# A change to a kernel

A Trainium2 kernel in raw Bass. Each change is traced through the code before it is run; then its result is given, and at the end why.

## The inputs

From the reference program:

~~~python
D_MODEL = 1024
BATCH = 1
SEQ = 256
DEPTH = 2
GRID_W = 64
CTX_LEN = 256
EPS = 1e-6
POOL_WINDOWS = (2, 4, 8, 16)
POOL_GROUP = 64
POOL_WIDTH = POOL_GROUP * len(POOL_WINDOWS)
MLA_HEADS = 8
MLA_NOPE = 64
MLA_ROPE = 32
MLA_QK = MLA_NOPE + MLA_ROPE
MLA_V = 64
MLA_Q_RANK = 384
MLA_KV_RANK = 256
MLA_WIDTH = MLA_HEADS * MLA_V
MLA_SCALE = MLA_QK ** -0.5
ROPE_BASE = 10000.0
Q_BLOCK = 128
ML_HEADS = 4
ML_DK = 64
ML_DV = 64
ML_WIDTH = ML_HEADS * ML_DV
ML_CHUNK = 64
NEG_INIT = -1e30
MIX_WIDTH = POOL_WIDTH + MLA_WIDTH + ML_WIDTH
IN_SIZES = (POOL_WIDTH, MLA_Q_RANK, MLA_KV_RANK, MLA_ROPE, ML_WIDTH, ML_WIDTH, ML_WIDTH, ML_WIDTH, 4 * ML_HEADS)
IN_WIDTH = 1968
PEER_HEADS = 8
PEER_KEYS = 128
PEER_EXPERTS = PEER_KEYS * PEER_KEYS
PEER_DKEY = 256
PEER_TOPK = 16
PEER_BLOCK = 128
kernel_name = "hybrid_pool_mla_mlstm_peer_dit"
_drawn_inputs = setup_inputs
def setup_inputs(seed: int = 0) -> dict:
    key = jax.random.key(seed)
    ks = jax.random.split(key, 32)
    nrm = lambda k, shape, s: jax.random.normal(k, shape, jnp.float32) * s
    D = D_MODEL
    i_bias = nrm(ks[20], (DEPTH, 2, ML_HEADS), 0.1)
    f_bias = 3.0 + nrm(ks[21], (DEPTH, 2, ML_HEADS), 0.5)
    gate_bias = jnp.stack([i_bias[:, 0], f_bias[:, 0], i_bias[:, 1], f_bias[:, 1]], axis=1).reshape(DEPTH, 4 * ML_HEADS)
    return {
        "x": nrm(ks[0], (BATCH, SEQ, D), 1.0),
        "c": nrm(ks[1], (BATCH, D), 1.0),
        "ctx": nrm(ks[2], (BATCH, CTX_LEN, D), 1.0),
        "c_ctx": nrm(ks[3], (D,), 1.0),
        "norm1_gain": 1.0 + nrm(ks[4], (DEPTH, D), 0.1),
        "norm2_gain": 1.0 + nrm(ks[5], (DEPTH, D), 0.1),
        "w_ada": nrm(ks[6], (DEPTH, D, 6 * D), 0.5 * D ** -0.5),
        "b_ada": nrm(ks[7], (DEPTH, 6 * D), 0.02),
        "w_in": nrm(ks[8], (DEPTH, D, IN_WIDTH), D ** -0.5),
        "pool_w": nrm(ks[9], (DEPTH, len(POOL_WINDOWS), POOL_GROUP, POOL_GROUP), POOL_GROUP ** -0.5),
        "pool_scale": 1.0 + nrm(ks[10], (DEPTH, POOL_WIDTH), 0.1),
        "mla_q_norm": 1.0 + nrm(ks[11], (DEPTH, MLA_Q_RANK), 0.1),
        "mla_kv_norm": 1.0 + nrm(ks[12], (DEPTH, MLA_KV_RANK), 0.1),
        "w_uq": nrm(ks[13], (DEPTH, MLA_Q_RANK, MLA_HEADS * MLA_QK), MLA_Q_RANK ** -0.5),
        "w_ukv": nrm(ks[14], (DEPTH, MLA_KV_RANK, MLA_HEADS * (MLA_NOPE + MLA_V)), MLA_KV_RANK ** -0.5),
        "q_norm": 1.0 + nrm(ks[15], (DEPTH, MLA_QK), 0.1),
        "k_norm": 1.0 + nrm(ks[16], (DEPTH, MLA_QK), 0.1),
        "ml_gate_bias": gate_bias,
        "ml_out_norm": 1.0 + nrm(ks[17], (DEPTH, ML_HEADS, ML_DV), 0.1),
        "w_out": nrm(ks[18], (DEPTH, MIX_WIDTH, D), MIX_WIDTH ** -0.5),
        "peer_wq": nrm(ks[19], (DEPTH, D, PEER_HEADS * PEER_DKEY), D ** -0.5),
        "peer_subkeys": nrm(ks[22], (DEPTH, PEER_HEADS, 2, PEER_KEYS, PEER_DKEY // 2), (PEER_DKEY // 2) ** -0.5),
        "peer_u": nrm(ks[23], (DEPTH, PEER_EXPERTS, D), D ** -0.5),
        "peer_v": nrm(ks[24], (DEPTH, PEER_EXPERTS, D), 1.0),
    }
def setup_inputs(seed=0):
    import zlib
    import numpy as np
    out = dict(_drawn_inputs(seed))
    spreads = {}
    factors = {'mla_q_norm': 3.724, 'q_norm': 3.897, 'k_norm': 3.409}
    for name, (base, spread) in spreads.items():
        noise = np.random.default_rng([zlib.crc32(name.encode()), seed]).standard_normal(out[name].shape)
        drawn = base * np.exp(spread * noise) if base else spread * noise
        out[name] = jnp.asarray(drawn.astype(out[name].dtype))
    for name, factor in factors.items():
        out[name] = (out[name] * factor).astype(out[name].dtype)
    return out
~~~

## The kernel

This version passes the check below. Parts that the changes do not touch are left out, as marked.

~~~python
from collections import namedtuple
from contextlib import ExitStack
import numpy as np
import concourse.bass as bass
from concourse import mybir
ALU = mybir.AluOpType
ACT = mybir.ActivationFunctionType
AX = mybir.AxisListType
F32 = mybir.dt.float32
I32 = mybir.dt.int32
U32 = mybir.dt.uint32
P = 128
D = 1024
KC = D // P
SEQ = 256
CTX = 256
COLS = SEQ + CTX
DEPTH = 2
# ... lines 19 to 34 left out
HALF = P // 2
WT = 256
BIG = KC * WT
ADA_TILES = 6 * D // WT
# ... lines 39 to 44 stand in the diff
OUT_TILES = D // WT
UQ_COLS = 3 * 384
LAYER_TILES = ADA_TILES + IN_TILES + OUT_TILES + 1
FAST = 7
# ... lines 49 to 82 left out
def rest_at(n):
    return 13 + 2.85 * n
def parts(p):
    return ((0,), (1,)) if alone(p) else ((0, 1),)
def span(ts):
    return slice(P * ts[0], P * ts[-1] + P)
# ... lines 89 to 104 left out
FIRST, HELD = 4, 8
# ... lines 106 to 125 left out
        at = BEHIND_AT + 203
# ... lines 127 to 139 left out
        at = BEHIND_AT + 180
# ... lines 141 to 151 left out
        use = min((u for u in uses(e, out_places) if u[2] <= m < u[3]), key=lambda u: last.get(u, -1))
# ... lines 153 to 164 left out
PB_ADA, PB_G1, PB_G2, PB_PS, PB_QN, PB_KVN, PB_GI, PB_GF = 0, 48, 56, 64, 66, 69, 71, 72
PB_QG, PB_KG, PB_ML = 73, 73 + QK, 73 + 2 * QK
PB = PB_ML + MH * MD
C_ID, C_ONE = 0, 128
C_MASK = 256
C_INV = C_MASK + DIRS * 384
C_COS = C_INV + 2 * 256
C_SIN = C_COS + 32
# ... lines 173 to 179 stand in the diff
        at = BASE[p]
        uses = []
        for t in range(IN_TILES):
            own = [n for n, g in enumerate(groups(p)) if g[2] == t]
# ... lines 184 to 194 left out
    fast = [(0, "ada", j, j - 20, j - 20) for j in range(ADA_FIRST)]
    fast += [(0, "rest", n, rest_at(n), rest_at(n)) for n in range(REST)]
# ... lines 197 to 237 left out
        at = next(part, None)
# ... lines 239 to 243 left out
        at = next(head[2], None)
# ... lines 245 to 250 left out
    for at in part:
# ... lines 252 to 255 left out
        self.at = next(part, None)
# ... lines 257 to 261 left out
        self.sem = ctx.enter_context(nc.semaphore(name))
        self.counts = counts
        self.starts = [sum(counts[:n]) for n in range(len(counts))]
    def at(self, phase, n):
        assert 0 < n <= self.counts[phase]
        return self.starts[phase] + n
def build(nc, x_in, c_in, par_in, con_in, w_in, wq_in, uq_in, pw_in, uv_tabs, out):
    with ExitStack() as ctx:
        def sb(name, shape, dt=F32):
            return ctx.enter_context(nc.sbuf_tensor(name, shape, dt))
        def sem(name):
            return ctx.enter_context(nc.semaphore(name))
        def signal(name, *counts):
            return Signal(ctx, nc, name, counts)
        bank = [ctx.enter_context(nc.psum_tensor(f"bank{i}", [P, 512], F32)) for i in range(6)]
        acc = ctx.enter_context(nc.psum_tensor("bank67", [P, 1024], F32))
        bank += [acc[:, 0:512], acc[:, 512:1024]]
        b_query, b_aside = bank[5], bank[4]
        xT = sb("xT", [P, KC, COLS])
        hT = sb("hT", [P, 2, KC, SEQ])
# ... lines 282 to 288 stand in the diff
        rms = sb("rms", [P, SEQ])
        gcol = sb("gcol", [P, 2, 4, 8])
        gst = sb("gst", [P, 4])[0:8]
        rowss = sb("rowss", [P, 3, 8])
        mden = sb("mden", [P, 3, 16])
        asm = sb("asm", [P, 2, 4])
        fast = sb("fast", [P, FAST, BIG])
        back = sb("back", [P, BACK, BIG])
        qring = sb("qring", [P, 2, KC + 1, P])
        hrow = sb("hrow", [P, 3, D])
        diag = sb("diag", [P, DIAGS, HALF])
        keysA = sb("keysA", [P, 2, 2, 2, PKEYS])
        keysB = sb("keysB", [P, 4, 2, 2, PKEYS])
        cand = sb("cand", [P, 896])
        s2 = sb("s2", [P, 256])
        pq = sb("pq", [P, 2, SEQ])
        yrow = sb("yrow", [P, D])
        topv = sb("topv", [P, 2, 2, PTOP])
        topiu = sb("topiu", [P, 2, 2, PTOP], U32)
        bi = sb("bi", [P, PTOP], U32)
        araw = sb("araw", [P, 2, QUAD])
        gact = sb("gact", [P, QUAD])
        coef = sb("coef", [P, QUAD])
        bv = sb("bv", [P, 2, QUAD])
        wts = sb("wts", [P, 2, QUAD])
        idx = sb("idx", [P, 2, QUAD], I32)
# ... lines 315 to 320 stand in the diff
        def part(off, a, b=None, c=None):
            if b is None:
                return mix[:, off:off + a]
# ... lines 324 to 356 left out
        ident = con[:, C_ID:C_ID + P]
        ones = con[:, C_ONE:C_ONE + P]
        ones8 = con[0:8, C_ONE:C_ONE + 1].to_broadcast([8, SEQ])
        masks = con[:, C_MASK:C_MASK + DIRS * 384].rearrange("p (e j) -> p e j", e=2)
        inv = con[:, C_INV:C_INV + 512].rearrange("p (c j) -> p c j", c=2)
# ... lines 362 to 368 stand in the diff
        def slot(e, m):
            region, place = RINGS[e][m][0]
            if region == "fast":
# ... lines 372 to 376 left out
            return hT[:, 1, :, :].rearrange("p k c -> p (k c)")
# ... lines 378 to 381 left out
        def own_h(p):
            return hT[:, PHASES[p][1], :, :]
        def cols(p):
            s = PHASES[p][1]
            return slice(s * SEQ, (s + 1) * SEQ)
        def tile_cols(p, t):
            o = PHASES[p][1] * SEQ + t * P
            return slice(o, o + P)
        def own_cols(p, j):
            ts = parts(p)[j]
            o = PHASES[p][1] * SEQ
            return slice(o + P * ts[0], o + P * ts[-1] + P)
# ... lines 394 to 406 left out
        back_landed = [sem(f"back_landed{i}") for i in range(BACK)]
        query_landed = [sem(f"query_landed{i}") for i in range(8)]
        places = sorted({entry[0] for table in RINGS for entry in table})
# ... lines 410 to 418 stand in the diff
        norms = [3 + n if n else 2 for n in ends]
        squares_ = [13 + KC * n if n else 10 for n in ends]
        chans = [KC + KC * n for n in ends]
# ... lines 422 to 426 left out
        sq_ready, sq_used = signal("sq_ready", *squares_), signal("sq_used", *squares_)
        ms_ready, rt_ready = signal("ms_ready", *norms), signal("rt_ready", *norms)
        hx_ready, h_ready = signal("hx_ready", *chans), signal("h_ready", *chans)
        in_mm, in_evac = signal("in_mm", *ng), signal("in_evac", *ng)
        pad_done = signal("pad_done", 1, 1, 1, 1)
        lnf_ready, gm_ready = signal("lnf_ready", 1, 1, 1, 1), signal("gm_ready", 1, 1, 1, 1)
        em_ready = signal("em_ready", *when(1))
        zr_mm, zr_evac = signal("zr_mm", 1, 1, 1, 1), signal("zr_evac", 1, 1, 1, 1)
        gt_mm, gc_ready = signal("gt_mm", 1, 1, 1, 1), signal("gc_ready", 1, 1, 1, 1)
        zn_ready = signal("zn_ready", *[5 if w else 2 for w in full])
        pool_ready, pool_mm, pool_out = signal("pool_ready", *when(1)), signal("pool_mm", *when(1)), signal("pool_out", *when(1))
        st_mm, marg_ready, mE_ready = signal("st_mm", *when(MH)), signal("marg_ready", *when(MH)), signal("mE_ready", *when(MH))
        mP_ready, sc_mem = signal("mP_ready", *when(2 * MH)), signal("sc_mem", *when(MH))
        num_mm, num_evac = signal("num_mm", *when(MH)), signal("num_evac", *when(MH))
        hq_ready, hsq_ready, hss_ready, hrt_ready = (signal(n, *when(1)) for n in ("hq_ready", "hsq_ready", "hss_ready", "hrt_ready"))
        ml_ready, mt_mm, mt_evac = signal("ml_ready", *when(1)), signal("mt_mm", *when(1)), signal("mt_evac", *when(1))
        qk_mm, row_evac = signal("qk_mm", *ni2), signal("row_evac", *ni2)
        row_ready, rss_ready, rsq_ready, rown_ready = (signal(n, *ni) for n in ("row_ready", "rss_ready", "rsq_ready", "rown_ready"))
        tr_mm, tr_evac = signal("tr_mm", *ni2), signal("tr_evac", *ni2)
        sc_mm, smax, e_done, p_ready = (signal(n, *when(16)) for n in ("sc_mm", "smax", "e_done", "p_ready"))
        pt_mm, pt_ready, pv_mm = (signal(n, *when(16)) for n in ("pt_mm", "pt_ready", "pv_mm"))
        attn_out = signal("attn_out", *when(8))
        out_mm, x_mid = signal("out_mm", *[KC * n for n in ends]), signal("x_mid", *[KC * n for n in ends])
# ... lines 450 to 452 left out
        pq_mm, pq_ready, psc_mm, keys_ready = (signal(n, *[len(asks) for asks in ASKS]) for n in ("pq_mm", "pq_ready", "psc_mm", "keys_ready"))
        top_done, idx_ready = signal("top_done", *each(PH)), signal("idx_ready", *each(PH))
        hr_mm, hr_ready = signal("hr_mm", *each(4)), signal("hr_ready", *each(4))
        sub_ready, ex_ready, w_ready = (signal(n, *each(QUADS)) for n in ("sub_ready", "ex_ready", "w_ready"))
        dotted, diag_ready, v_used = (signal(n, *each(SLOTS)) for n in ("dotted", "diag_ready", "v_used"))
        y_ready, yt_mm, x_part = signal("y_ready", *each(1)), signal("yt_mm", *each(2)), signal("x_part", *each(2))
# ... lines 459 to 485 left out
        def spent(p, kind, n):
            if kind == "ada":
                return ada_mm, ada_mm.at(0, n + 1)
            if kind == "rest":
                return rest_mm, rest_mm.at(0, n + 1)
# ... lines 491 to 508 left out
        def _(sp):
            def load(dst, kind, p, n, landed_):
                if kind == "uq":
                    sp.dma_start(dst[:, 0:UQ_COLS], uq_in[2 * PHASES[p][0] + n]).then_inc(landed_, 16)
                else:
                    sp.dma_start(dst, weight_rows(p, kind, n)).then_inc(landed_, 16)
            sp.dma_start(cT, c_in).then_inc(c_loaded, 16)
            sp.dma_start(con[:, :], con_in).then_inc(con_loaded, 16)
# ... lines 517 to 556 left out
        def _(g):
            def gather(e, m):
                Q, n = divmod(m, QUAD)
# ... lines 560 to 573 left out
        def _(a):
            steps = [0]
            def link(ins):
                steps[0] += 1
                ins.then_inc(act_step, 1)
                a.wait_ge(act_step, steps[0])
            def square(p, n, src, cs=slice(0, SEQ)):
                if n >= 2:
                    a.wait_ge(sq_used.sem, sq_used.at(p, n - 1))
                a.activation(sq[:, n % 2, cs], src, ACT.Square).then_inc(sq_ready.sem, 1)
            def root(p, n, cs=slice(0, SEQ)):
# ... lines 585 to 604 stand in the diff
                a.wait_ge(hx_ready.sem, hx_ready.at(p, which * KC + k + 1))
                h = own_h(p)[:, k, cs]
                a.activation(h, h, ACT.Identity, scale=A[:, l, k, s:s + 1],
                             bias=modT[:, l, shift + k, s:s + 1]).then_inc(h_ready.sem, 1)
# ... lines 609 to 623 left out
            def projected(p):
                l, s, whole = PHASES[p]
                kT, vr, mk, v1 = own(p)
                for g, (name, n, t) in enumerate(groups(p)):
                    yield in_at(g) + 3
                    a.wait_ge(in_mm.sem, in_mm.at(p, g + 1))
                    src = bank[g % 2]
                    if name == "gate":
                        a.activation(gi, src[0:8, 0:SEQ], ACT.Identity, bias=par[0:8, l, PB_GI:PB_GI + 1])
                        a.activation(gf, src[32:40, 0:SEQ], ACT.Identity, bias=par[0:8, l, PB_GF:PB_GF + 1])
                        ins = a.activation(zkc[64:64 + ROPE, :], src[64:64 + ROPE, 0:SEQ], ACT.Copy)
                    if name == "zkv":
                        ins = a.activation(zkvT[:, n, :], src[:, 0:SEQ], ACT.Copy)
                    if name == "mk":
                        ins = a.activation(mk[:, n, :], src[:, 0:SEQ], ACT.Copy)
                    if name == "pool":
                        if n == 0:
                            a.wait_ge(pad_done.sem, pad_done.at(p, 1))
                        ins = a.activation(pu[:, n, PAD:PAD + SEQ], src[:, 0:SEQ], ACT.Copy)
                    if name == "zq":
                        ins = a.activation(zqT[:, n, :], src[:, 0:SEQ], ACT.Copy)
                    if name == "v":
                        ins = a.activation(v1[:, n, :, 0:MD], src[:, 0:WT].rearrange("p (h d) -> p h d", h=MH), ACT.Copy)
                    if name == "mq":
                        ins = a.activation(mqT[:, n, :], src[:, 0:SEQ], ACT.Copy, scale=MD ** -0.5)
                    if name == "o":
                        ins = a.activation(osig[:, n, :], src[:, 0:WT], ACT.Sigmoid)
                    ins.then_inc(in_evac.sem, 1)
            def gates(p):
# ... lines 653 to 660 left out
                a.activation(zkr, bank[2][:, 0:2 * ROPE].rearrange("p (t r) -> p t r", t=2), ACT.Copy).then_inc(zr_evac.sem, 1)
# ... lines 662 to 668 left out
                a.activation(gcol[:, 0:nq, 2 * s:2 * s + 2, :], bank[2][:, 0:nq * 16].rearrange("p (q t r) -> p q t r", q=nq, t=2),
                             ACT.Copy).then_inc(gc_ready.sem, 1)
# ... lines 671 to 713 left out
            def numbers(p):
                for h in range(MH):
                    yield TIMES[p].ml + TIMES[p].ml_step * h + TIMES[p].num + 2
                    a.wait_ge(num_mm.sem, num_mm.at(p, h + 1))
                    a.activation(numS[:, :, :, h, :], memory_banks(p)[3][:, 0:260].rearrange("p (q e d) -> p q e d", q=2, e=2),
                                 ACT.Copy).then_inc(num_evac.sem, 1)
# ... lines 720 to 727 left out
                a.activation(own_h(p)[:, 6:8, :], memory_banks(p)[3].rearrange("p (c j) -> p c j", c=2), ACT.Copy).then_inc(mt_evac.sem, 1)
# ... lines 729 to 761 left out
            def row_turned(p):
                kT, vr, mk, v1 = own(p)
                qT = qTs[alone(p)]
                for j, (t, what) in enumerate(items(p)):
                    yield row_at(p, j) + 11
                    for f in range(2):
                        a.wait_ge(tr_mm.sem, tr_mm.at(p, 2 * j + f + 1))
                        a.activation((qT if what == "q" else kT)[0:QK, 4 * f:4 * f + 4, t * P:(t + 1) * P],
                                     bank[2 + f][0:QK, :].rearrange("p (h j) -> p h j", h=4), ACT.Copy).then_inc(tr_evac.sem, 1)
# ... lines 771 to 783 left out
            def prob_turned(p):
                n, pt = chunks(p), rows_of(p)[4]
                for j in range(8):
                    for f in range(2):
# ... lines 788 to 792 left out
                        a.activation(pt[:, f, 0:n, :], bank[2][:, 0:n * P].rearrange("p (j q) -> p j q", q=P), ACT.Copy).then_inc(pt_ready.sem, 1)
# ... lines 794 to 809 left out
            def asked(e, n):
# ... lines 811 to 813 left out
                src = bank[3] if n < HELD and n % 2 else b_query
                cs = span(ASKS[e][n][1])
                a.activation(pq[:, n % 2, cs], src[:, cs], ACT.Copy).then_inc(pq_ready.sem, 1)
            def keys(e, n):
                u, ts = ASKS[e][n]
                sx, h, c = u // HC, u % HC // 2, u % 2
                hp, rows = h // 2, slice(HALF * (h % 2), HALF * (h % 2) + HALF)
                a.wait_ge(psc_mm.sem, psc_mm.at(e, n + 1))
                both = b_aside[:, :].rearrange("p (t a n) -> p t a n", t=2, a=2)
                if 0 in ts:
                    if hp >= 2:
                        a.wait_ge(top_done.sem, top_done.at(e, 2 * PH * sx + 2 * (hp - 2) + 2))
                    ins = a.activation(keysA[rows, hp % 2, :, c, :], both[rows, 0, :, :], ACT.Copy)
                if 1 in ts:
                    if sx:
                        a.wait_ge(top_done.sem, top_done.at(e, PH * (2 * sx - 1) + 2 * hp + 2))
                    ins = a.activation(keysB[rows, hp, :, c, :], both[rows, 1, :, :], ACT.Copy)
                ins.then_inc(keys_ready.sem, 1)
            def rows_in(e, i, half, f):
# ... lines 833 to 836 left out
                a.activation(hrow[:, (2 * i + half) % 3, f * 512:(f + 1) * 512], b_aside[:, :], ACT.Copy).then_inc(hr_ready.sem, 1)
# ... lines 838 to 840 left out
            def gated(e, m):
                Q, n = divmod(m, QUAD)
# ... lines 843 to 846 left out
                link(a.activation(coef[:, n:n + 1], gact[:, n:n + 1], ACT.Copy, scale=wts[:, Q % 2, n:n + 1]))
                if m >= DIAGS:
                    a.wait_ge(v_used.sem, v_used.at(e, freed(e, m - DIAGS)))
                a.activation(diag[:, m % DIAGS, :], two, ACT.Copy, scale=coef[:, n:n + 1]).then_inc(diag_ready.sem, 1)
            def sums_out(e, i):
# ... lines 852 to 854 left out
                a.activation(yrow[:, :], acc[:, :], ACT.Copy).then_inc(y_ready.sem, 1)
# ... lines 856 to 869 left out
            def experts(e, behind):
                nt = nts[e]
                answer = {slot_: u for u, slot_ in ASKED[e].items()}
                for m in range(SLOTS * nt):
                    Q, n = divmod(m, QUAD)
                    i, r = divmod(Q, QUADS)
# ... lines 876 to 893 left out
                sums_out(e, nt - 1)
            a.dma_start(xT[:, :, :], x_in).then_inc(loaded, 16)
            a.dma_start(par[:, :, :], par_in).then_inc(loaded, 16)
# ... lines 897 to 903 stand in the diff
            experts(0, Behind(merge(shifted(mixer(1), BEHIND_AT), shifted(mixer(2), SECOND_AT))))
            for _ in mixer(3):
                pass
            experts(1, Behind(merge()))
        @block.vector
        def _(v):
            steps = [0]
            def link(ins):
                steps[0] += 1
                ins.then_inc(dve_step, 1)
                v.wait_ge(dve_step, steps[0])
# ... lines 915 to 923 stand in the diff
                                                op0=ALU.add, op1=ALU.mult))
# ... lines 925 to 940 stand in the diff
                if n == 1 and p:
                    v.wait_ge(hx_ready.sem, hx_ready.starts[p])
                if n == 2:
# ... lines 944 to 948 left out
                v.tensor_scalar(rms[:, cs], norm_bank(n)[:, cs], 1.0 / width, EPS, ALU.mult, ALU.add).then_inc(ms_ready.sem, 1)
            def inverse(p, n, cs=slice(0, SEQ)):
# ... lines 951 to 974 left out
            def gates(p):
# ... lines 976 to 981 left out
                v.tensor_tensor_scan(BB[:, ::-1], ones8, lf[:, ::-1], starts[1], ALU.mult, ALU.add)
                link(v.tensor_tensor_scan(BF, ones8, lf, starts[0], ALU.mult, ALU.add))
# ... lines 984 to 994 left out
                if whole:
                    v.tensor_tensor(BF, BF, MF, ALU.add)
                    link(v.tensor_tensor(BB, BB, MB, ALU.add))
                for j, (f_, b_) in enumerate(((cF, cB), (MF, MB), (BF, BB))[0:3 if whole else 1]):
                    yield at + 3 + j
                    link(v.tensor_scalar(gu, b_, con[0:8, C_DIR + 1:C_DIR + 2], None, ALU.mult))
                    link(v.scalar_tensor_tensor(out=gcm[:, j, :], in0=f_, scalar=con[0:8, C_DIR:C_DIR + 1], in1=gu,
                                                op0=ALU.mult, op1=ALU.add))
                v.sem_inc(gm_ready.sem, 1)
            def low_rank(p):
                l, s, whole = PHASES[p]
                def scaled(z, n, gains):
                    for k in range(n):
                        v.scalar_tensor_tensor(out=z[:, k, :], in0=z[:, k, :], scalar=par[:, l, gains + k:gains + k + 1],
# ... lines 1009 to 1066 left out
            def combine(p):
# ... lines 1068 to 1079 left out
                v.tensor_tensor(hs, hn[:, :, 0, :, :], hn[:, :, 1, :, :], ALU.add).then_inc(hq_ready.sem, 1)
# ... lines 1081 to 1083 left out
                v.tensor_scalar(mden[:, 0, 0:8], mden[:, 0, 0:8], 1.0 / MD, EPS, ALU.mult, ALU.add).then_inc(hss_ready.sem, 1)
# ... lines 1085 to 1092 left out
            def row_norms(p):
                l, s, whole = PHASES[p]
                rowbuf, rowsq, rtmp = rows_of(p)[0:3]
                for j, (t, what) in enumerate(items(p)):
# ... lines 1097 to 1103 left out
                    v.tensor_scalar(rowss[:, 0, :], rowss[:, 0, :], 1.0 / QK, EPS, ALU.mult, ALU.add).then_inc(rss_ready.sem, 1)
# ... lines 1105 to 1148 left out
            def residual(p, j):
                l, s, whole = PHASES[p]
                cs = span(parts(p)[j])
                for k in range(KC):
# ... lines 1153 to 1155 left out
                    v.scalar_tensor_tensor(out=x, in0=bank[k % 2][:, cs], scalar=modT[:, l, 16 + k, s:s + 1], in1=x,
                                           op0=ALU.mult, op1=ALU.add).then_inc(x_mid.sem, 1)
# ... lines 1158 to 1173 left out
            def top_keys(e, H, c, half_step):
# ... lines 1175 to 1183 left out
                else:
                    if c:
                        v.sem_inc(top_done.sem, 1)
                    link(v.max(tv[:, 8:16], s2[:, 0:P]))
                    mark(v.max_index(ti[:, 8:16], tv[:, 8:16], s2[:, 0:P]))
            def choose(e, H, step):
# ... lines 1190 to 1196 left out
                if step == 0:
                    v.tensor_copy(tf, topiu[:, H % 2, :, :])
                    link(v.tensor_tensor(c3, topv[:, H % 2, 0, :].unsqueeze(2).to_broadcast([P, PTOP, PTOP]),
                                         topv[:, H % 2, 1, :].unsqueeze(1).to_broadcast([P, PTOP, PTOP]), ALU.add))
# ... lines 1201 to 1212 left out
                if step == 3:
                    mark(v.tensor_tensor(eq, cand[:, 832:864].rearrange("p (c s) -> p c s", c=2).unsqueeze(3).to_broadcast([P, 2, PTOP, PTOP]),
                                         iota16.unsqueeze(1).unsqueeze(1).to_broadcast([P, 2, PTOP, PTOP]), ALU.is_equal))
                if step == 4:
                    mark(v.tensor_tensor(eq, eq, tf.unsqueeze(2).to_broadcast([P, 2, PTOP, PTOP]), ALU.mult))
                if step == 5:
                    link(v.tensor_reduce(cand[:, 864:896], cand[:, 256:768].rearrange("p (s j) -> p s j", j=PTOP), AX.X, ALU.add))
                    to = idx[:, Q % 2, :].rearrange("p (k a) -> p a k", a=2)[:, half, :]
                    v.scalar_tensor_tensor(out=to, in0=cand[:, 864:880], scalar=float(PKEYS),
                                           in1=cand[:, 880:896], op0=ALU.mult, op1=ALU.add).then_inc(idx_ready.sem, 1)
# ... lines 1223 to 1234 left out
            def gate_weights(e, Q):
# ... lines 1236 to 1238 left out
                link(v.tensor_reduce(esum[:, 0, :], b3, AX.X, ALU.add))
                link(v.reciprocal(esum[:, 1, :], esum[:, 0, :]))
                v.tensor_tensor(w3, b3, esum[:, 1, :].unsqueeze(2).to_broadcast([P, 2, PTOP]), ALU.mult).then_inc(w_ready.sem, 1)
            def dot(e, m):
                Q, n = divmod(m, QUAD)
# ... lines 1244 to 1250 left out
            def add_experts(e, i, f):
                t = TILES[e][i]
                v.wait_ge(yt_mm.sem, yt_mm.at(e, 2 * i + f + 1))
                for j in range(4):
                    k = 4 * f + j
                    x = xT[:, k, t * P:(t + 1) * P]
                    ins = v.scalar_tensor_tensor(out=x, in0=b_aside[:, j * P:(j + 1) * P], scalar=modT[:, e, 40 + k, t // 2:t // 2 + 1],
                                                 in1=x, op0=ALU.mult, op1=ALU.add)
# ... lines 1259 to 1264 left out
            def experts(e, behind):
                nq = QUADS * nts[e]
                for Q in range(nq):
                    i, r = divmod(Q, QUADS)
                    for n in range(QUAD):
# ... lines 1270 to 1275 left out
                            if n == 25:
                                gate_weights(e, Q + 1)
                        if r == 0 and i and n in (6, 10):
                            add_experts(e, i - 1, (n - 6) // 4)
# ... lines 1280 to 1286 stand in the diff
            for _ in mixer(3):
                pass
            experts(1, Behind(merge()))
        @block.tensor
        def _(t_):
            def weight(p, kind, n):
                ring, s, uses = PLACES[(p, kind, n)]
                t_.wait_ge((fast_landed if ring == "fast" else back_landed)[s], 16 * uses)
                return (fast if ring == "fast" else back)[:, s, :]
            def wide(p, kind, n):
# ... lines 1297 to 1344 stand in the diff
            def norm1(p):
                for k in range(KC):
                    yield k // 2 + 2
# ... lines 1348 to 1350 left out
            def projections(p):
                for g, (name, n, tile) in enumerate(groups(p)):
                    first = g == 0 or groups(p)[g - 1][2] != tile
                    for step, (k0, k1) in enumerate(((0, 3), (3, 6), (6, 8))):
                        yield in_at(g) + step
                        if step == 0 and first:
                            w = wide(p, "in", tile)
                        if step == 0 and g >= 2:
                            t_.wait_ge(in_evac.sem, in_evac.at(p, g - 1))
                        for k in range(k0, k1):
                            if g == 0:
                                t_.wait_ge(h_ready.sem, h_ready.at(p, k + 1))
                            if name in ("v", "o"):
                                mm = t_.matmul(bank[g % 2][:, 0:WT], own_h(p)[:, k, n * P:(n + 1) * P], w[:, k, :],
# ... lines 1365 to 1402 left out
            def pooling(p):
# ... lines 1404 to 1407 left out
                for c in range(2):
                    for f in range(2):
                        half = slice(64 * f, 64 * f + 64)
                        mm = t_.matmul(bank[2][half, c * SEQ:(c + 1) * SEQ], poolw[half, c, :], pa_[half, c, PAD:PAD + SEQ], start=True, stop=True)
                mm.then_inc(pool_mm.sem, 1)
            def memory_scores(p):
                for h in range(MH):
                    at = TIMES[p].ml + TIMES[p].ml_step * h
                    yield at
                    f, c = slice(64 * (h % 2), 64 * (h % 2) + 64), h // 2
# ... lines 1418 to 1582 left out
            def query(e, n, k0, k1):
# ... lines 1584 to 1592 left out
                dst = bank[3] if n < HELD and n % 2 else b_query
# ... lines 1594 to 1657 left out
            def experts(e, behind):
# ... lines 1659 to 1661 left out
                for m in range(SLOTS * nt):
                    i, n = divmod(m, SLOTS)
# ... lines 1664 to 1687 left out
            for _ in merge(ada(), ada_rest(), mixer(0)):
# ... lines 1689 to 1693 left out
def constants():
    con = np.zeros((P, CB), np.float32)
    con[:, C_ID:C_ID + P] = np.eye(P)
    con[:, C_ONE:C_ONE + P] = 1.0
    key = np.arange(P)[:, None]
    query = np.arange(-P, SEQ)[None, :]
    for e, allowed in enumerate((query >= key, query <= key)):
        con[:, C_MASK + e * 384:C_MASK + (e + 1) * 384] = np.where(allowed, 0.0, NEG)
    t = np.arange(SEQ)
    for g, w in enumerate(WINDOWS):
        n = np.clip(t + w // 2, 0, SEQ) - np.clip(t - w // 2, 0, SEQ)
        o = C_INV + (g // 2) * 256
        con[(g % 2) * 64:(g % 2) * 64 + 64, o:o + 256] = 1.0 / n
    per = ROPE // 2
    freqs = np.float32(ROPE_BASE) ** (-np.arange(0, per, 2, dtype=np.float32) / np.float32(per))
    row = (t // GRID_W).astype(np.float32)
    col = (t % GRID_W).astype(np.float32)
    ang = np.concatenate([row[:, None] * freqs, col[:, None] * freqs], axis=-1)
    con[:, C_COS:C_COS + 32] = np.cos(ang).reshape(2, P, 16).transpose(1, 0, 2).reshape(P, 32)
    con[:, C_SIN:C_SIN + 32] = np.sin(ang).reshape(2, P, 16).transpose(1, 0, 2).reshape(P, 32)
    con[0:4, C_DIR] = 1.0
# ... lines 1715 to 1721 stand in the diff
    import concourse.bacc as _bacc
    from concourse.bass_utils import run_bass_kernel_spmd as _run
    i = {k: np.asarray(v) for k, v in inputs.items()}
    f32 = np.float32
    def chan(a, n):
        return a.reshape(n, P).T
    x_in = np.concatenate([i["x"][0], i["ctx"][0]], axis=0).T.reshape(KC, P, COLS).transpose(1, 0, 2)
    c_in = np.stack([i["c"][0], i["c_ctx"]], axis=-1).reshape(KC, P, 2).transpose(1, 0, 2)
    par = np.zeros((P, DEPTH, PB), f32)
    tiles = np.zeros((DEPTH, LAYER_TILES, P, BIG), f32)
    wq = np.zeros((DEPTH, HC, P, KC + 1, P), f32)
    for l in range(DEPTH):
        par[:, l, PB_ADA:PB_ADA + 48] = chan(i["b_ada"][l], 48)
        par[:, l, PB_G1:PB_G1 + 8] = chan(i["norm1_gain"][l], 8)
        par[:, l, PB_G2:PB_G2 + 8] = chan(i["norm2_gain"][l], 8)
        par[:, l, PB_PS:PB_PS + 2] = chan(i["pool_scale"][l], 2)
        par[:, l, PB_QN:PB_QN + 3] = chan(i["mla_q_norm"][l], 3)
        par[:, l, PB_KVN:PB_KVN + 2] = chan(i["mla_kv_norm"][l], 2)
        gb = i["ml_gate_bias"][l].reshape(4, MH)
        par[0:4, l, PB_GI], par[4:8, l, PB_GI] = gb[0], gb[2]
        par[0:4, l, PB_GF], par[4:8, l, PB_GF] = gb[1], gb[3]
        par[:, l, PB_QG:PB_QG + QK] = i["q_norm"][l]
        par[:, l, PB_KG:PB_KG + QK] = i["k_norm"][l]
        par[:, l, PB_ML:PB_ML + MH * MD] = i["ml_out_norm"][l].reshape(-1)
        w = i["w_in"][l]
        g = w[:, 1952:1968].reshape(D, 4, MH)
        gate = np.zeros((D, P), f32)
# ... lines 1749 to 1753 left out
        wi = np.concatenate([gate, zkv, mk, pool, zq, mv, mq, o], axis=1)
        at = 0
        for m in (i["w_ada"][l], wi, i["w_out"][l]):
            n = m.shape[1] // WT
            tiles[l, at:at + n] = m.reshape(KC, P, n, WT).transpose(2, 1, 0, 3).reshape(n, P, BIG)
# ... lines 1759 to 1766 left out
    def put(name, a):
        a = np.ascontiguousarray(a)
        arrays[name + "_dram"] = a
        return nc.dram_tensor(name + "_dram", a.shape, mybir.dt.from_np(a.dtype), kind="ExternalInput").ap()
    args = [put("x", x_in), put("c", c_in), put("par", par), put("con", constants()),
            put("w", tiles.reshape(DEPTH * LAYER_TILES, P, BIG)), put("wq", wq.reshape(DEPTH * HC, P, (KC + 1) * P)),
            put("uq", uq.reshape(DEPTH * 2, P, UQ_COLS)), put("pw", pw)]
    args.append([put(f"uv{l}", np.concatenate([i["peer_u"][l], i["peer_v"][l]], axis=1)) for l in range(DEPTH)])
# ... lines 1775 to 1777 left out
    return np.ascontiguousarray(r.results[0]["out_dram"].transpose(2, 1, 0)).reshape(1, SEQ, D)
~~~

## The check

Each version is built for the chip and then run in the instruction-level simulator with its race detector on. The run must end, and the outputs must be finite and agree with the reference within bounds. A version can fail by a data race, a semaphore race, a deadlock, NaN or inf, wrong values, a read of memory that it has not written, or a refusal by the build. The simulator fills memory that was never written with NaN and refuses most reads of bytes that still belong to an earlier tile.

## Change 1, to the kernel above

~~~diff
--- before.py
+++ after.py
@@ -39,6 +39,9 @@
 ADA_FIRST = 2 * D // WT
 REST_OF = (ADA_TILES - ADA_FIRST, ADA_TILES)
 REST = sum(REST_OF)
+GROUP = 8
+BLOCKS = 2 * GROUP
+REST_GROUPS = REST // GROUP
 STRIPS = 4
 STRIP = P // STRIPS
 IN_TILES = 8
@@ -173,7 +176,7 @@
 C_DIR = C_SIN + 32
 C_IOTA = C_DIR + 2
 C_SEL = C_IOTA + 16
-C_TWO = C_SEL + 2
+C_TWO = C_SEL + BLOCKS
 CB = C_TWO + HALF
 def main_loads():
     def mixer(p):
@@ -282,7 +285,6 @@
         con = sb("con", [P, CB])
         par = sb("par", [P, DEPTH, PB])
         poolw = sb("poolw", [P, 2, PGROUP])
-        cS = sb("cS", [P, KC, STRIP])
         modT = sb("modT", [P, DEPTH, 48, 2])
         A1 = sb("A1", [P, DEPTH, KC, 2])
         A2 = sb("A2", [P, DEPTH, KC, 2])
@@ -315,6 +317,7 @@
         esum = sb("esum", [P, 3, 2])
         yflat, kflat = yrow[:, :], keysB[:, :, :, :, :].rearrange("p a b c n -> p (a b c n)")
         hflat = hrow[:, :, :].rearrange("p b d -> p (b d)")
+        spread = hT[:, 0, :, 0:STRIP + BLOCKS - 2]
         modrow = keysA[:, 0, :, :, :].rearrange("p b c n -> p b (c n)")
         cT = pq[:, 0, 0:2 * KC].rearrange("p (k s) -> p k s", k=KC)
         mix = sb("mix", [P, 12624])
@@ -362,7 +365,7 @@
         cos = con[:, C_COS:C_COS + 32].rearrange("p (t f) -> p t f", t=2)
         sin = con[:, C_SIN:C_SIN + 32].rearrange("p (t f) -> p t f", t=2)
         iota16 = con[:, C_IOTA:C_IOTA + 16]
-        select = con[:, C_SEL:C_SEL + 2]
+        select = con[:, C_SEL:C_SEL + BLOCKS]
         two = con[:, C_TWO:C_TWO + HALF]
         more_q = part(W, 4, KC + 1, P)
         sixth_q, seventh_q = part(3072, KC + 1, P), part(5448, KC + 1, P)
@@ -410,9 +413,9 @@
         landed = {place: sem(f"landed_{place[0]}{place[1]}") for place in places}
         cs_clear, cs_ready, s_out = sem("cs_clear"), sem("cs_ready"), sem("s_out")
         dve_step, act_step = sem("dve_step"), sem("act_step")
-        ada_mm, ada_row, ada_tr = signal("ada_mm", ADA_FIRST), signal("ada_row", ADA_FIRST), signal("ada_tr", ADA_FIRST)
-        rest_mm, rest_row, rest_tr = signal("rest_mm", REST), signal("rest_row", REST), signal("rest_tr", REST)
-        rest_scaled = sem("rest_scaled")
+        ada_mm, ada_row, ada_tr = signal("ada_mm", ADA_FIRST), signal("ada_row", 1), signal("ada_tr", 1)
+        rest_mm, rest_row, rest_tr = signal("rest_mm", REST), signal("rest_row", REST_GROUPS), signal("rest_tr", REST_GROUPS)
+        rest_scaled = signal("rest_scaled", REST_GROUPS)
         mod_ready = signal("mod_ready", 1, 1)
         full = [whole for l, s, whole in PHASES]
         ends = [len(parts(p)) if full[p] else 0 for p in range(4)]
@@ -585,20 +588,16 @@
                 a.wait_ge(ms_ready.sem, ms_ready.at(p, n))
                 a.activation(rms[:, cs], rms[:, cs], ACT.Sqrt).then_inc(rt_ready.sem, 1)
             def ada_rows():
-                l = 0
-                for j in range(ADA_FIRST):
-                    yield 2 * j - 7.5
-                    a.wait_ge(ada_mm.sem, ada_mm.at(l, j + 1))
-                    if j >= 2:
-                        a.wait_ge(ada_tr.sem, ada_tr.at(l, j - 1))
-                    a.activation(modrow[:, j % 2, :], bank[4 + j % 2][:, 0:WT], ACT.Copy).then_inc(ada_row.sem, 1)
+                yield 2 * ADA_FIRST - 9.5
+                a.wait_ge(ada_mm.sem, ada_mm.at(0, ADA_FIRST))
+                a.activation(modrow[:, 1, :], bank[4][:, 0:WT], ACT.Copy).then_inc(ada_row.sem, 1)
             def rest_rows():
-                for n in range(REST):
-                    yield rest_at(n) + 1
-                    a.wait_ge(rest_mm.sem, rest_mm.at(0, n + 1))
-                    if n >= 2:
-                        a.wait_ge(rest_tr.sem, rest_tr.at(0, n - 1))
-                    a.activation(modrow[:, n % 2, :], bank[5][:, 0:WT], ACT.Copy).then_inc(rest_row.sem, 1)
+                for g in range(REST_GROUPS):
+                    yield rest_at(GROUP * g + GROUP - 1) + 1
+                    a.wait_ge(rest_mm.sem, rest_mm.at(0, GROUP * g + GROUP))
+                    if g:
+                        a.wait_ge(rest_tr.sem, rest_tr.at(0, g))
+                    a.activation(modrow[:, g % 2, :], bank[5][:, 0:WT], ACT.Copy).then_inc(rest_row.sem, 1)
             def modulate(p, which, k, cs=slice(0, SEQ)):
                 l, s, whole = PHASES[p]
                 A, shift = ((A1, 0), (A2, 24))[min(which, 1)]
@@ -897,7 +896,7 @@
             a.dma_start(poolw[:, :, :], pw_in[0]).then_inc(poolw_loaded, 16)
             a.wait_ge(c_loaded, 16)
             a.wait_ge(cs_clear, 1)
-            link(a.activation(cS[:, :, 0:2], cT, ACT.Silu))
+            link(a.activation(spread[:, :, BLOCKS - 2:BLOCKS], cT, ACT.Silu))
             a.sem_inc(cs_ready, 1)
             for _ in merge(ada_rows(), rest_rows(), mixer(0)):
                 pass
@@ -915,9 +914,11 @@
             def mark(ins):
                 steps[0] += 1
                 ins.then_inc(dve_step, 1)
-            def modulation(l, m0, m1, src, scales):
-                link(v.tensor_tensor(modT[:, l, m0:m1, :], src[:, 2 * m0:2 * m1].rearrange("p (b s) -> p b s", s=2),
-                                     par[:, l, PB_ADA + m0:PB_ADA + m1].unsqueeze(2).to_broadcast([P, m1 - m0, 2]), ALU.add))
+            def modulation(l, m0, src, scales):
+                for b in range(2):
+                    ins = v.tensor_tensor(modT[:, l, m0 + b:m0 + BLOCKS:2, :], src[:, b * BLOCKS:(b + 1) * BLOCKS].rearrange("p (j s) -> p j s", s=2),
+                                          par[:, l, PB_ADA + m0 + b:PB_ADA + m0 + BLOCKS:2].unsqueeze(2).to_broadcast([P, GROUP, 2]), ALU.add)
+                link(ins)
                 for A, sc, g_ in scales:
                     link(v.scalar_tensor_tensor(out=A[:, l, :, :], in0=modT[:, l, sc:sc + 8, :], scalar=1.0,
                                                 in1=par[:, l, g_:g_ + 8].unsqueeze(2).to_broadcast([P, 8, 2]),
@@ -925,16 +926,15 @@
             mix_scale, ff_scale = (A1, 8, PB_G1), (A2, 32, PB_G2)
             def first_scales():
                 yield 8.5
-                v.wait_ge(ada_tr.sem, ada_tr.at(0, ADA_FIRST))
-                modulation(0, 0, 16, bank[2], [mix_scale])
+                v.wait_ge(ada_tr.sem, ada_tr.at(0, 1))
+                modulation(0, 0, bank[2], [mix_scale])
                 v.sem_inc(mod_ready.sem, 1)
-                yield rest_at(REST_OF[0]) - 1
-                v.wait_ge(rest_tr.sem, rest_tr.at(0, REST_OF[0]))
-                modulation(0, 16, 48, bank[5][:, WT - 32:], [ff_scale])
-                v.sem_inc(rest_scaled, 1)
-                yield rest_at(REST) + 1
-                v.wait_ge(rest_tr.sem, rest_tr.at(0, REST))
-                modulation(1, 0, 48, bank[5][:, WT + 64:], [mix_scale, ff_scale])
+                for g in range(REST_GROUPS):
+                    yield rest_at(GROUP * g + GROUP - 1) + 2
+                    v.wait_ge(rest_tr.sem, rest_tr.at(0, g + 1))
+                    l, m0 = divmod(BLOCKS * (g + ADA_FIRST // GROUP), 48)
+                    modulation(l, m0, bank[5][:, WT + 2 * BLOCKS * g:], ([mix_scale], [], [ff_scale])[m0 // BLOCKS])
+                    v.sem_inc(rest_scaled.sem, 1)
                 v.sem_inc(mod_ready.sem, 1)
             def mean(p, n, squares_used, width, cs=slice(0, SEQ)):
                 v.wait_ge(sq_used.sem, sq_used.at(p, squares_used))
@@ -1280,7 +1280,7 @@
                         behind.run(Q * QUAD + n)
                 for f in range(2):
                     add_experts(e, nts[e] - 1, f)
-            v.memset(cS[:, :, :], 0.0).then_inc(cs_clear, 1)
+            v.memset(spread, 0.0).then_inc(cs_clear, 1)
             for _ in merge(mixer(0), first_scales()):
                 pass
             experts(0, Behind(merge(shifted(mixer(1), BEHIND_AT), shifted(mixer(2), SECOND_AT))))
@@ -1297,48 +1297,36 @@
                 return weight(p, kind, n).rearrange("p (k c) -> p k c", k=KC)
             def strip(k):
                 return slice(STRIP * (k % STRIPS), STRIP * (k % STRIPS + 1))
+            def conditions(j):
+                return slice(BLOCKS - 2 - 2 * j, BLOCKS - 2 - 2 * j + STRIP)
+            def ada_tile(dst, j, w):
+                for k in range(KC):
+                    mm = t_.matmul(dst[strip(k), 0:WT], spread[:, k, conditions(j)], w[:, k, :],
+                                   start=(j == 0 and k < STRIPS), stop=(j == GROUP - 1 and k >= KC - STRIPS))
+                return mm
             def ada():
-                def turn(j):
-                    t_.wait_ge(ada_row.sem, ada_row.at(0, j + 1))
-                    for b in range(2):
-                        o = (2 * j + b) * 2
-                        mm = t_.matmul(bank[2][:, o:o + 2], modrow[:, j % 2, b * P:(b + 1) * P], select, start=True, stop=True)
-                    mm.then_inc(ada_tr.sem, 1)
-                for j in range(ADA_FIRST + 1):
+                for j in range(ADA_FIRST):
                     yield 2 * j - 8
-                    if j < ADA_FIRST:
-                        w = wide(0, "ada", j)
-                        if j >= 2:
-                            t_.wait_ge(ada_row.sem, ada_row.at(0, j - 1))
-                        for k in range(KC):
-                            mm = t_.matmul(bank[4 + j % 2][strip(k), 0:WT], cS[:, k, :], w[:, k, :], start=(k < STRIPS), stop=(k >= KC - STRIPS))
-                        mm.then_inc(ada_mm.sem, 1)
-                    if j:
-                        turn(j - 1)
+                    ada_tile(bank[4], j, wide(0, "ada", j)).then_inc(ada_mm.sem, 1)
+                yield 2 * ADA_FIRST - 8
+                t_.wait_ge(ada_row.sem, ada_row.at(0, 1))
+                for b in range(2):
+                    mm = t_.matmul(bank[2][:, b * BLOCKS:(b + 1) * BLOCKS], modrow[:, 1, b * P:(b + 1) * P], select, start=True, stop=True)
+                mm.then_inc(ada_tr.sem, 1)
             def ada_rest():
-                def turn(n):
-                    t_.wait_ge(rest_row.sem, rest_row.at(0, n + 1))
-                    for b in range(2):
-                        o = WT + 2 * (2 * n + b)
-                        mm = t_.matmul(bank[5][:, o:o + 2], modrow[:, n % 2, b * P:(b + 1) * P], select, start=True, stop=True)
-                    mm.then_inc(rest_tr.sem, 1)
                 for n in range(REST):
-                    if n == REST_OF[0]:
-                        yield rest_at(n) - 1.5
-                        turn(n - 1)
+                    g, j = divmod(n, GROUP)
                     yield rest_at(n)
-                    if n and n != REST_OF[0]:
-                        turn(n - 1)
-                    if n == REST_OF[0]:
-                        t_.wait_ge(rest_scaled, 1)
-                    w = wide(0, "rest", n)
-                    if n == 0:
-                        t_.wait_ge(ada_row.sem, ada_row.at(0, ADA_FIRST))
-                    for k in range(KC):
-                        mm = t_.matmul(bank[5][strip(k), 0:WT], cS[:, k, :], w[:, k, :], start=(k < STRIPS), stop=(k >= KC - STRIPS))
-                    mm.then_inc(rest_mm.sem, 1)
-                yield rest_at(REST)
-                turn(REST - 1)
+                    if g and j == 0:
+                        t_.wait_ge(rest_scaled.sem, rest_scaled.at(0, g))
+                    ada_tile(bank[5], j, wide(0, "rest", n)).then_inc(rest_mm.sem, 1)
+                    if j == GROUP - 1:
+                        yield rest_at(n) + 1.5
+                        t_.wait_ge(rest_row.sem, rest_row.at(0, g + 1))
+                        for b in range(2):
+                            o = WT + BLOCKS * (2 * g + b)
+                            mm = t_.matmul(bank[5][:, o:o + BLOCKS], modrow[:, g % 2, b * P:(b + 1) * P], select, start=True, stop=True)
+                        mm.then_inc(rest_tr.sem, 1)
             def sum_square(p, n, first, last, cs=slice(0, SEQ), norm=1):
                 t_.wait_ge(sq_ready.sem, sq_ready.at(p, n + 1))
                 t_.matmul(norm_bank(norm)[:, cs], ones, sq[:, n % 2, cs], start=first, stop=last).then_inc(sq_used.sem, 1)
@@ -1715,7 +1703,7 @@
     con[4:8, C_DIR + 1] = 1.0
     con[:, C_IOTA:C_IOTA + 16] = np.arange(16)
     for j in range(STRIPS):
-        con[STRIP * j, C_SEL] = con[STRIP * j + 1, C_SEL + 1] = 1.0
+        con[STRIP * j:STRIP * j + BLOCKS, C_SEL:C_SEL + BLOCKS] = np.eye(BLOCKS)
     con[:, C_TWO:C_TWO + HALF] = np.tile(np.eye(HALF), (2, 1))
     return con
 def kernel(**inputs):
~~~

### Trace

1. The hunks, in order.
- Constants: `GROUP = 8`, `BLOCKS = 16`. With `ADA_TILES = 24` and `ADA_FIRST = 8`, `REST = 16 + 24 = 40` and `REST_GROUPS = 5`.
- `C_TWO` moves by 14 columns, so `con` and `con_in` widen.
- `cS` is removed. `spread` is `hT[:, 0, :, 0:46]`, shape [128, 8, 46].
- `select` becomes 16 columns wide.
- Signals: `ada_row` and `ada_tr` count 1; `rest_row`, `rest_tr` and `rest_scaled` count 5. `ada_mm` and `rest_mm` still count tiles.
- ScalarE: one bank copy per group into `modrow`; the Silu writes `spread[:, :, 14:16]`.
- VectorE: `modulation` handles 16 blocks with two strided adds; `first_scales` loops over five groups; the memset is of `spread`.
- TensorE: `ada_tile` accumulates eight tiles in one bank; transposes run once per group.
- `constants()`: a 16x16 identity in each strip.

2. Arithmetic of a tile. `conditions(0)` is 14:46, `conditions(3)` is 8:40, `conditions(7)` is 0:32; all lie inside 46 columns. The two condition columns sit at 14 and 15, so they are stationary columns 0,1 for j=0, 6,7 for j=3, and 14,15 for j=7. Output rows 2j and 2j+1 of each strip get tile j, and every other row gets zeros added. The memset covers all 46 columns, so no NaN enters the product.

3. Do the start flags keep the sum? `start=(j == 0 and k < STRIPS)` fires for k=0..3, each at `strip(k)`, which is exactly one 32-partition quadrant. The Trainium skill's PSUM page says the clear covers the whole bank over the written quadrants only, so four clears hit four separate quadrants. k=4..7 and all later j add. `stop` is set for j=7, k=4..7. Within `ada_rest`, the `start=True` transposes into bank 5 columns 256 and up come after j=7 and before the next j=0, so they cut no open group.

4. Groups are now open across yields, so could another matmul's start in bank 4 or 5 fall between tiles? Bank 4 is open for times -8 to 6, and `norm1` runs from time 2 using `norm_bank`, whose body is left out. `norm_bank(n)` takes no phase. Mixers 1 and 2 use it while `experts(0)` uses `b_aside` (bank 4) and `b_query` (bank 5), which points to banks outside those two. Printed mixer lines show banks 0 to 3. `memory_banks` and the score banks are left out. The old code already held bank 5 columns 0:256 and its results at 256:416 over this same stretch, so a second tenant would have met those writes and VectorE reads in one bank. Nothing printed opens a conflicting start.

5. Select and transposed layout. Rows 32q to 32q+15 hold eye(16); rows 16 to 31 of each strip are zero from `np.zeros`. The matmul of `modrow[:, 1, b*128:(b+1)*128]` with `select` gives [128, 16], column 2j+s being block 2j+b summed over four strips. The read `src[:, b * BLOCKS:(b + 1) * BLOCKS]` as (j s) goes to `modT[:, l, m0 + b:m0 + BLOCKS:2, :]`. For m0=0, b=1 that is 1,3,...,15: eight entries matching `GROUP`. For m0=32 the end is 48, in range. Each add has one PSUM input. The stepped slices are ordinary free-dimension steps.

6. Group mapping. `divmod(16*(g+1), 48)` gives (0,16), (0,32), (1,0), (1,16), (1,32). Rest tiles 0..7 are layer 0 tiles 8..15, blocks 16..31; tiles 16..23 are layer 1 tiles 0..7. The scale lists are [], ff, mix, [], ff. `mix_scale` reads blocks 8..15 and `ff_scale` 32..39, both inside the group just written. Bank 5 offsets 256+32g end at 416.

7. Is the b=0 add complete when its result is read? Only b=1 is linked. VectorE is a strict FIFO, and both adds precede the wait on `dve_step`, as with the `BF`/`BB` pair. The following `scalar_tensor_tensor` reads `modT` after that wait, and the Trainium skill's VectorE page grants that a semaphore or an intervening op clears the stale read: b=0 has b=1 and the wait behind it.

8. Semaphores, first group: PE tiles at -8..6 raise `ada_mm` to 8. ACT at 6.5 waits 8, copies bank 4, and raises `ada_row` to 1. PE at 8 waits 1, transposes, raises `ada_tr`. VectorE at 8.5 waits 1.
Rest g=0: the last tile is at rest_at(7)=32.95; ACT at 33.95 waits `rest_mm` 8; PE at 34.45 waits `rest_row` 1; VectorE at 34.95 waits `rest_tr` 1; PE tile 8 at 35.8 waits `rest_scaled` 1. Middle g=2 repeats this with 24, 3, 3, 3. g=4: 40, 5, 5, and no wait follows on `rest_scaled`. Each producer's time is below its consumer's, so no cycle arises here. All `at` arguments lie within the counts.

9. Bank collisions and `modrow`. ACT reads bank 5 after `rest_mm` while PE holds at `rest_row`; VectorE reads it after `rest_tr` while PE holds at `rest_scaled`. For g=1 `modrow[:, 1]` was last read by the ada transposes; the wait on `rest_tr` 1 follows those in PE order, and matmuls complete in order. For g>=2 the half was read two groups earlier. The removed wait on `ada_row` 8 before rest tile 0 guarded bank 5, which ada no longer writes.

10. Weight slots: `spent` waits on `ada_mm.at(0, n + 1)` and `rest_mm.at(0, n + 1)`, still raised per tile by the last matmul. Closed.

11. Riskiest place: `spread` lives in `hT[:, 0]` until tile 39 (time 124), while phase 0 writes `own_h(0) = hT[:, PHASES[0][1]]`. Is that half 1? `PHASES` is left out. `ends` and `zn_ready` allow a phase that is not whole; the output needs only x, so this is layer 1's context. It must be among phases 1 and 2 run behind `experts(0)` or phase 3 before `experts(1)`. Phase 3 feeds the final experts, so it is x of layer 1, and phase 2 is layer 1's context. That needs the context's layer 0 expert results while `experts(0)` still runs, so the context is mixed first: phase 0 has s=1. `hT[:, 0]` is then idle until phase 1.

12. Is the first phase 1 write ordered after PE's reads? VectorE passes `rest_tr.at(0, 5)` in `first_scales` before `experts(0)`. PE raised that after its last `ada_tile`. The norm's h writes come later on VectorE, and ACT's modulate waits `hx_ready`. The printed hT alias returns half 1. Whether `rows_of(0)` borrows half 0 is in lines left out.

13. Startup: VectorE clears, `cs_clear` goes to ACT, the Silu is linked, then `cs_ready`. PE's wait on `cs_ready` is in lines left out and its name is unchanged. The layer 0 gains for `residual` arrive at 57.75 instead of 57.6, in VectorE program order.

14. Space: `cS` frees 1024 bytes per partition and `con` adds 56. Closed.

15. No fault follows from the printed lines. The riskiest new access is PE's long read of `hT[:, 0]`; it closes by phase 0 being the context and by the wait `v.wait_ge(rest_tr.sem, rest_tr.at(0, g + 1))` at g=4. What remains is unseen sharing of banks 4 and 5 or of `hT[:, 0]`. The forecast is a pass.

Verdict before the run: it passes the check (chance of passing: 86 in 100).

### Result

The version passed the check. It also gave the right result on a Trainium2 chip.

## Why change 1 passed

A near version failed with a data race:

~~~text
PsumBankConflict: PSUM bank conflict (core 0): DVE READ(bank5) and the earlier PE WRITE(bank5) both use PSUM bank 5, partitions 0-31, and nothing orders them: the earlier instruction is PE instruction #217 and engine DVE is only synchronized with PE instructions through #212.
Prior Instruction I-16264 :  PE Matmult out=[dt.float32@bank5_set:[[512, 32], [1, 256]]] in=[dt.float32@fast_set+5120:[[14336, 128], [1, 256]], dt.float32@hT_set+1038:[[4096, 128], [1, 32]]] start_tensor_calc=False stop_tensor_calc=False tile_size=(128, 32) tile_position=(0, 0) 
[cut]
~~~

From that version to this one:

~~~diff
--- before.py
+++ after.py
@@ -416,4 +416,5 @@
         ada_mm, ada_row, ada_tr = signal("ada_mm", ADA_FIRST), signal("ada_row", 1), signal("ada_tr", 1)
         rest_mm, rest_row, rest_tr = signal("rest_mm", REST), signal("rest_row", REST_GROUPS), signal("rest_tr", REST_GROUPS)
+        rest_scaled = signal("rest_scaled", REST_GROUPS)
         mod_ready = signal("mod_ready", 1, 1)
         full = [whole for l, s, whole in PHASES]
@@ -930,8 +931,9 @@
                 v.sem_inc(mod_ready.sem, 1)
                 for g in range(REST_GROUPS):
-                    yield rest_at(GROUP * g + GROUP) + 0.5
+                    yield rest_at(GROUP * g + GROUP - 1) + 2
                     v.wait_ge(rest_tr.sem, rest_tr.at(0, g + 1))
                     l, m0 = divmod(BLOCKS * (g + ADA_FIRST // GROUP), 48)
                     modulation(l, m0, bank[5][:, WT + 2 * BLOCKS * g:], ([mix_scale], [], [ff_scale])[m0 // BLOCKS])
+                    v.sem_inc(rest_scaled.sem, 1)
                 v.sem_inc(mod_ready.sem, 1)
             def mean(p, n, squares_used, width, cs=slice(0, SEQ)):
@@ -1316,7 +1318,9 @@
                     g, j = divmod(n, GROUP)
                     yield rest_at(n)
+                    if g and j == 0:
+                        t_.wait_ge(rest_scaled.sem, rest_scaled.at(0, g))
                     ada_tile(bank[5], j, wide(0, "rest", n)).then_inc(rest_mm.sem, 1)
                     if j == GROUP - 1:
-                        yield rest_at(n + 1) - 0.5
+                        yield rest_at(n) + 1.5
                         t_.wait_ge(rest_row.sem, rest_row.at(0, g + 1))
                         for b in range(2):
~~~

In this version eight tiles accumulate in bank 5 columns 0:256. The group's transposes land in the same bank from column 256, and VectorE reads them there. The next group's first tile writes the bank again. The rule, from the Trainium skill's PSUM page and the message, is that two engines may not use one bank and quadrant unordered, even at disjoint columns.

The easiest break is therefore VectorE's read of group g against tile j=0 of the next group. It holds because `link(ins)` waits for the second add, `v.sem_inc(rest_scaled.sem, 1)` follows, and PE stops at `t_.wait_ge(rest_scaled.sem, rest_scaled.at(0, g))` before that tile.

The near version lacked this signal. Its message names a DVE read of bank 5 and a PE write of columns 0:256, partitions 0-31. The stationary offset is 1038 = 4*256 + 14, so k=4 and j=0: a group's first tile, in `strip(0)`. DVE was synchronized with PE only through #212, while the write was #217. The transposes' `rest_tr` lets VectorE start but does not hold PE back. The moved yields put VectorE's turn, `rest_at(GROUP * g + GROUP - 1) + 2`, before the next tile's `rest_at(n)`, so the new wait can be met. The passing run and the chip result agree with this.

The trace in hindsight. Step 9 decided it: "VectorE reads it after `rest_tr` while PE holds at `rest_scaled`", with the values run in step 8 and the linked add in step 7.

Step 13 is false: "The layer 0 gains for `residual` arrive at 57.75". `residual` reads `modT` blocks 16+k, that is 16 to 23, which group g=0 writes at 34.95. 57.75 is group g=1, blocks 32 to 47.

Step 11 guessed the order of `PHASES`, which is left out. Steps 4, 12 and 13 also left doubts to unseen lines: other uses of banks 4 and 5, a loan of `hT[:, 0]`, and PE's wait on `cs_ready`. The pass shows that none of these broke the run; it does not confirm the guessed phase order.

To carry over. When another engine reads partial results in a PSUM bank and quadrant before the next accumulation group writes there, check that the reader's completion holds back that group's first matmul, even where the columns are disjoint.
